# A change to a kernel

A Trainium2 kernel in Tile for eight cores. Each change is traced through the code before it is run; then its result is given, and at the end why.

## The inputs

From the reference program:

~~~python
D_MODEL = 4096
BATCH = 1
SEQ = 256
DEPTH = 1
D_MIX = D_MODEL
D_GLA = D_MIX // 2
D_S5 = D_MIX - D_GLA
GLA_HEADS = 4
GLA_DK_TOTAL = D_GLA // 2
GLA_DK = GLA_DK_TOTAL // GLA_HEADS
GLA_DV = D_GLA // GLA_HEADS
GLA_GATE_RANK = 16
GLA_GATE_TAU = 16.0
GLA_CHUNK = 64
S5_GROUP = 16
S5_GROUPS = D_S5 // S5_GROUP
S5_STATE = 64
S5_DT_MIN = 1e-3
S5_DT_MAX = 1e-1
DEEPNORM_ALPHA = (2.0 * DEPTH) ** 0.25
DEEPNORM_BETA = (8.0 * DEPTH) ** -0.25
NORM_EPS = 1e-5
SPLIT_IDX = (
    GLA_DK_TOTAL,
    2 * GLA_DK_TOTAL,
    2 * GLA_DK_TOTAL + D_GLA,
    2 * GLA_DK_TOTAL + D_GLA + GLA_GATE_RANK,
    2 * GLA_DK_TOTAL + 2 * D_GLA + GLA_GATE_RANK,
    2 * GLA_DK_TOTAL + 2 * D_GLA + GLA_GATE_RANK + D_S5,
)
D_IN = 2 * GLA_DK_TOTAL + 2 * D_GLA + GLA_GATE_RANK + 2 * D_S5
kernel_name = 'hymba_gla_s5_deepnorm_adaln'
_first_inputs = setup_float32
_narrow_inputs = setup_float32
~~~

The reference program's inputs, by name, type and shape, before any split over the cores:

~~~text
x: bfloat16 [1, 256, 4096]
c: bfloat16 [1, 4096]
w_ada: bfloat16 [1, 4096, 12288]
b_ada: bfloat16 [1, 12288]
w_in: bfloat16 [1, 4096, 10256]
w_gla_gate: bfloat16 [1, 16, 1024]
b_gla_gate: bfloat16 [1, 1024]
gla_norm_g: bfloat16 [1, 512]
s5_lambda_re: bfloat16 [1, 128, 64]
s5_lambda_im: bfloat16 [1, 128, 64]
s5_log_dt: bfloat16 [1, 128]
s5_b_re: bfloat16 [1, 128, 64, 16]
s5_b_im: bfloat16 [1, 128, 64, 16]
s5_c_re: bfloat16 [1, 128, 16, 64]
s5_c_im: bfloat16 [1, 128, 16, 64]
s5_d: bfloat16 [1, 2048]
w_glu: bfloat16 [1, 2048, 2048]
b_glu: bfloat16 [1, 2048]
w_out: bfloat16 [1, 4096, 4096]
ln_g: bfloat16 [1, 4096]
ln_b: bfloat16 [1, 4096]
~~~

## The kernel

This version passes the check below.

~~~python
import math
from concourse import mybir
import concourse.bass as bass
from concourse.libnrt import PhysicalAddress, get_dma_mask_from_physical
from concourse.replica_groups import logical_to_physical_core_id
BF = mybir.dt.bfloat16
F32 = mybir.dt.float32
ALU = mybir.AluOpType
ACT = mybir.ActivationFunctionType
ALL8 = ("core_a", "core_b", "hbm")
HEAD = ("core_a", "core_b")
ALPHA = 2.0 ** 0.25
EPS = 1e-5
TWO_PI = 2.0 * math.pi
C1 = 6.28125
C2 = TWO_PI - C1
MAGIC = 12582912.0
DEPTH = 4
def input_shard_spec():
    return {
        "x": (None, None, ALL8),
        "w_out": (None, None, ALL8),
        "w_glu": (None, None, ALL8),
        "b_glu": (None, ALL8),
        "ln_g": (None, ALL8),
        "ln_b": (None, ALL8),
        "s5_lambda_re": (None, ALL8, None),
        "s5_lambda_im": (None, ALL8, None),
        "s5_log_dt": (None, ALL8),
        "s5_b_re": (None, ALL8, None, None),
        "s5_b_im": (None, ALL8, None, None),
        "s5_c_re": (None, ALL8, None, None),
        "s5_c_im": (None, ALL8, None, None),
        "s5_d": (None, ALL8),
        "w_gla_gate": (None, None, HEAD),
        "b_gla_gate": (None, HEAD),
        "gla_norm_g": (None, "hbm"),
    }
def kernel(tc, ins, outs):
    nc = tc.nc
    V, S, G, PE, SP = nc.vector, nc.scalar, nc.gpsimd, nc.tensor, nc.sync
    pid = nc.partition_id()
    out = outs[0]
    from contextlib import ExitStack
    ET = mybir.EngineType
    with ExitStack() as es:
        sb = es.enter_context(tc.sbuf_pool(name="sb", bufs=1))
        wp = es.enter_context(tc.sbuf_pool(name="wp", bufs=14))
        ps = es.enter_context(tc.psum_pool(name="ps", bufs=1))
        pscr = es.enter_context(tc.psum_pool(name="pscr", bufs=2))
        def T(shape, dt, name):
            return sb.tile(shape, dt, name=name)
        def bank(tag, dt=F32):
            n = 512 if dt == F32 else 1024
            return ps.tile([128, n], dt, name="pb_" + tag, tag=tag)
        def scr(dt=F32):
            n = 512 if dt == F32 else 1024
            return pscr.tile([128, n], dt, name="scr_" + ("f" if dt == F32 else "b"), tag="scr")
        xT_all = T([128, 8, 1088], BF, "xT_all")
        modA = [T([128, 8, 2], F32, f"modA{j}") for j in range(4)]
        qk2 = T([128, 2, 512], BF, "qk2")
        y_all = T([128, 8, 2, 256], BF, "y_all")
        ss_all = T([128, 8, 2], F32, "ss_all")
        st_all = [T([128, 8, 6 + 6 * t], F32, f"st_all{t}") for t in range(2)]
        shared = [xT_all, *modA, qk2, y_all, ss_all, *st_all]
        xTf = xT_all[:]
        og_all = xTf[:, :, 0:512]
        os_all = xTf[:, :, 512:1024]
        og_v = og_all.rearrange("p r (a b) -> p r a b", a=2)
        os_v = os_all.rearrange("p r (a b) -> p r a b", a=2)
        yf = y_all[:].rearrange("p r a b -> p r (a b)")
        fin = [yf, og_all]
        NG = 4 + 10
        cc = es.enter_context(tc.collective(replica_groups=[list(range(8))],
                                            shared_outs=[t[:] for t in shared], sems=NG))
        sems = iter(cc.sems)
        es.enter_context(tc.manual_schedule(engines={ET.PE, ET.DVE, ET.Activation, ET.SP, ET.Pool}))
        def gather(dst, src_ap):
            sem = next(sems)
            inc = cc.remote_dma_broadcast_einops(dst, src_ap, remote_sem=sem, repeat="R p f -> S p R f")
            cc.wait_inc(sem, inc, acquire=[dst])
        def send(dst, src, sem, arm, to):
            node = arm.node_id_4
            dp = logical_to_physical_core_id(arm.logical - arm.logical % 8 + to, node)
            mask = get_dma_mask_from_physical(arm.pa.phys, dp)
            pa = PhysicalAddress.from_phys(dp)
            cc.remote_dma(dst, src, remote_sem=sem, pid=pa.pnc, routing_id=arm.pa.rid, dma_engine_mask=mask)
        def incoming(arm, frm):
            node = arm.node_id_4
            sp = logical_to_physical_core_id(arm.logical - arm.logical % 8 + frm, node)
            return get_dma_mask_from_physical(sp, arm.pa.phys).bit_count()
        def gather_to_0(dst, src):
            sem = next(sems)
            for arm in tc.SwitchCoreId([ET.Pool], n=512):
                rank = arm.logical % 8
                send(dst[:, rank, :], src, sem, arm, 0)
                if rank == 0:
                    cc.wait_inc(sem, sum(incoming(arm, q) for q in range(8)), acquire=[dst])
        loads = []
        def ld(o, i):
            h = o.shape[1] // 2
            ld1(o[:, 0:h, :], i[:, 0:h, :])
            ld1(o[:, h:2 * h, :], i[:, h:2 * h, :])
        def ld1(o, i):
            bi = SP.dma_start(out=o, in_=i)
            if len(loads) >= DEPTH:
                tc.add_manual_dep(bi.ins, loads[-DEPTH].ins.name,
                                  mybir.DependencyInfo(mybir.DependencyClass.Sync, mybir.DependencyReason.DATA),
                                  reason="throttle")
            loads.append(bi)
            return bi
        ones_f = T([128, 128], F32, "ones_f")
        V.memset(ones_f[:], 1.0)
        ident_f = T([128, 128], F32, "ident_f")
        G.affine_select(out=ident_f[:], in_=ones_f[:], pattern=[[-1, 128]], compare_op=ALU.is_equal, fill=0.0,
                        base=0, channel_multiplier=1)
        ident = T([128, 128], BF, "ident")
        V.tensor_copy(ident[:], ident_f[:])
        ones_b = T([128, 1], BF, "ones_b")
        V.memset(ones_b[:], 1.0)
        w_ada, w_in, b_ada = ins["w_ada"], ins["w_in"], ins["b_ada"]
        ada_rows = w_ada[0].rearrange("(p k) n -> p k n", p=128)
        def load_ada(j, q):
            off = (pid // 4) * 4096 + (pid % 4) * 256 + 1024 * j
            t = wp.tile([128, 8, 256], BF, name="w")
            ld(t[:], ada_rows[:, 8 * q:8 * q + 8, bass.ds(off, 256)])
            return t
        def load_win(j, off, n):
            t = wp.tile([128, 8, 256], BF, name="w")
            ld(t[:], w_in[0, 1024 * j:1024 * j + 1024, bass.ds(off, n)].rearrange("(k p) n -> p k n", p=128))
            return t
        OQK = (pid % 2) * 1024 + (pid // 2) * 256
        OV = 2048 + pid * 256
        OZG = 4112 + pid * 256
        OU = 4112 + 2048 + pid * 256
        OZS = 4112 + 4096 + pid * 256
        xN = T([128, 2, 512], BF, "xN")
        SP.dma_start(out=xN[:], in_=ins["x"][0].rearrange("(t p) d -> p t d", p=128))
        xTo = T([128, 1088], BF, "xTo")
        SP.dma_start(out=xTo[:, 1024:1088].rearrange("p (a n) -> p a n", a=4),
                     in_=w_in[0, bass.ds(pid * 512, 512), 4096:4112].rearrange("(a p) n -> p a n", p=128))
        warm = T([128, 2], F32, "warm")
        S.activation(warm[:, 0:1], ones_f[:, 0:1], ACT.Tanh)
        c_t = T([128, 32], BF, "c_t")
        SP.dma_start(out=c_t[:], in_=ins["c"][0].rearrange("(p k) -> p k", p=128))
        prm = T([8, 3, 128], BF, "prm")
        ldt8 = T([8, 2], BF, "ldt8")
        b_t = T([128, 2, 8, 16], BF, "b_t")
        cn = T([128, 2, 2, 64], BF, "cn")
        bad = T([1, 4, 256], BF, "bad")
        ada_w = {0: [load_ada(0, 0)]}
        S.dma_start(out=prm[:, 0, :], in_=ins["s5_lambda_re"][0].rearrange("(j e) p -> j (e p)", e=2))
        S.dma_start(out=prm[:, 1, :], in_=ins["s5_lambda_im"][0].rearrange("(j e) p -> j (e p)", e=2))
        S.dma_start(out=ldt8[:], in_=ins["s5_log_dt"][0].rearrange("(j e) -> j e", e=2))
        ada_w[0].append(load_ada(0, 1))
        S.dma_start(out=cn[:, 0], in_=ins["s5_c_re"][0].rearrange("(f g) h p -> (g h) f p", f=2))
        S.dma_start(out=cn[:, 1], in_=ins["s5_c_im"][0].rearrange("(f g) h p -> (g h) f p", f=2))
        ada_w[0].append(load_ada(0, 2))
        bsrc = b_ada[0].rearrange("(g j r n) -> g j r n", j=4, r=4, n=256)
        SP.dma_start(out=bad[:], in_=bsrc[bass.ds(pid // 4, 1), :, bass.ds(pid % 4, 1), :].rearrange("g j r n -> g j (r n)"))
        ada_w[0].append(load_ada(0, 3))
        SP.dma_start(out=b_t[:, 0], in_=ins["s5_b_re"][0].rearrange("(j e) p h -> (e p) j h", e=2))
        SP.dma_start(out=b_t[:, 1], in_=ins["s5_b_im"][0].rearrange("(j e) p h -> (e p) j h", e=2))
        win = {0: [load_win(0, OU, 256)]}
        col = T([128, 4, 2], BF, "col")
        for n, nm in enumerate(("s5_d", "b_glu", "b_gla_gate", "gla_norm_g")):
            SP.dma_start(out=col[:, n, :], in_=ins[nm][0].rearrange("(f q) -> q f", f=2))
        ada_w[1] = [load_ada(1, q) for q in range(4)]
        win[0] += [load_win(0, o, 256) for o in (OQK, OV, OZG)]
        mhalf = T([128, 2], F32, "mhalf")
        V.memset(mhalf[:], -0.5)
        mask = T([128, 128], F32, "mask")
        G.affine_select(out=mask[:], in_=ones_f[:], pattern=[[1, 128]], compare_op=ALU.is_ge, fill=0.0,
                        base=0, channel_multiplier=-1)
        V.memset(mask[0:64, 64:128], 0.0)
        m4 = T([128, 4], F32, "m4")
        V.memset(m4[:], 0.0)
        for j4 in range(4):
            V.memset(m4[32 * j4:32 * j4 + 32, j4:j4 + 1], 1.0)
        nvec = T([128, 32], F32, "nvec")
        G.iota(nvec[:], [[1, 32]], base=0, channel_multiplier=0, allow_small_or_imprecise_dtypes=True)
        seg = T([128, 8, 64], F32, "seg")
        V.memset(seg[:], 1.0)
        V.memset(seg[:, :, 0:1], 0.0)
        s5o = {}
        for nm, shape in (("CA", [128, 2, 8, 9, 32]), ("KT", [128, 2, 8, 128])):
            s5o[nm] = T(shape, BF, nm)
            G.memset(s5o[nm][:], 0.0)
        wgg = T([128, 256], BF, "wgg")
        G.memset(wgg[:], 0.0)
        glT = T([128, 256], BF, "glT")
        G.memset(glT[:], 0.0)
        s5o["W"] = T([128, 2, 2, 8, 128], BF, "W")
        def silu_parts(dst, z, tmp):
            S.activation(tmp, z, ACT.Tanh, scale=0.5)
            V.scalar_tensor_tensor(dst, tmp, 1.0, z, ALU.add, ALU.mult)
        ct = T([128, 32], F32, "ct")
        S.activation(ct[:], c_t[:], ACT.Tanh, scale=0.5)
        pt = scr(BF)
        ptv = pt[:].rearrange("p (a b) -> p a b", a=4)
        for i in range(4):
            for t in range(2):
                PE.transpose(ptv[:, i, 128 * t:128 * t + 128], xN[:, t, 128 * i:128 * i + 128], ident[:])
        V.tensor_copy(xTo[:, 0:1024], pt[:])
        gather(xTf, xTo[:])
        cf = T([128, 32], F32, "cf")
        V.tensor_scalar(cf[:], c_t[:], 0.5, None, ALU.mult)
        sc = T([128, 32], BF, "sc")
        V.scalar_tensor_tensor(sc[:], ct[:], 1.0, cf[:], ALU.add, ALU.mult)
        hT = T([128, 32, 256], BF, "hT")
        xTv = [xT_all[:, kt // 4, 256 * (kt % 4):256 * (kt % 4) + 256] for kt in range(32)]
        gw = [xT_all[:, kt // 4, 1024 + 16 * (kt % 4):1040 + 16 * (kt % 4)] for kt in range(32)]
        prep_cm = tc.sbuf_pool(name="prep", bufs=1)
        prep_pool = prep_cm.__enter__()
        prep = s5_prep(tc, nc, T, prep_pool, scr, dict(prm=prm, ldt8=ldt8, b_t=b_t, cn=cn, ident=ident, ident_f=ident_f,
                                                       nvec=nvec, col=col, out=s5o))
        def step(n=1):
            for _ in range(n):
                next(prep, None)
        def gemv(j):
            pm = bank("b5")
            first = True
            for ctile in range(2):
                PE.matmul(pm[:, ctile:ctile + 1], bad[:, j, 128 * ctile:128 * ctile + 128], ones_b[0:1, 0:1],
                          start=first, stop=False, skip_group_check=True)
                first = False
            for q in range(4):
                for k in range(8):
                    for ctile in range(2):
                        PE.matmul(pm[:, ctile:ctile + 1], ada_w[j][q][:, k, 128 * ctile:128 * ctile + 128],
                                  sc[:, 8 * q + k:8 * q + k + 1], start=False, stop=(q == 3 and k == 7),
                                  skip_group_check=True)
            ms = T([128, 2], F32, f"ms{j}")
            S.copy(ms[:], pm[:, 0:2])
            gather(modA[j][:], ms[:])
        def make_h(j):
            s1 = T([128, 8], F32, f"s1_{j}")
            V.tensor_scalar(s1[:], modA[j][:, 4:8, :].rearrange("p r c -> p (r c)"), 1.0, None, ALU.add)
            sh = modA[j][:, 0:4, :].rearrange("p r c -> p (r c)")
            for i in range(8):
                kt = 8 * j + i
                if i % 2 == 1:
                    S.activation(hT[:, kt, :], xTv[kt], ACT.Identity, scale=s1[:, i:i + 1], bias=sh[:, i:i + 1])
                else:
                    V.tensor_scalar(hT[:, kt, :], xTv[kt], s1[:, i:i + 1], sh[:, i:i + 1], ALU.mult, ALU.add)
        p_u = bank("b0")
        p_qk = bank("b1")
        p_v = bank("b2")
        p_g = bank("b3")
        p_zg = bank("b4")
        def acc_T(pb, w, j, ks=range(8)):
            pv = pb[:].rearrange("p (a b) -> p a b", a=2)
            for k in ks:
                kt = 8 * j + k
                for f in range(2):
                    PE.matmul(pv[:, f, :], w[:, k, 128 * f:128 * f + 128], hT[:, kt, :],
                              start=(kt == 0 and f == 0), stop=(kt == 31), skip_group_check=True)
        def acc_v(w, j):
            for k in range(8):
                kt = 8 * j + k
                for t in range(2):
                    PE.matmul(p_v[:, 256 * t:256 * t + 256], hT[:, kt, 128 * t:128 * t + 128], w[:, k, :],
                              start=(kt == 0 and t == 0), stop=(kt == 31), skip_group_check=True)
        def acc_g(j):
            for kt in range(8 * j, 8 * j + 8):
                i = 32 * (kt % 4)
                PE.matmul(p_g[i:i + 16, 0:256], gw[kt], hT[:, kt, :], start=(kt < 4), stop=(kt >= 28),
                          skip_group_check=True, tile_position=(0, i))
        step(4)
        gemv(0)
        step(1)
        make_h(0)
        step(1)
        for i in range(4):
            SP.dma_start(out=wgg[32 * i:32 * i + 16, :], in_=ins["w_gla_gate"][0])
        win[1] = [load_win(1, OU, 256)]
        ada_w[2] = [load_ada(2, q) for q in range(4)]
        win[1] += [load_win(1, o, 256) for o in (OQK, OV, OZG)]
        badg = T([1, 512], BF, "badg")
        SP.dma_start(out=badg[:], in_=b_ada[0:1, bass.ds(pid * 512 + 8192, 512)])
        win[2] = [load_win(2, OU, 256)]
        ada_w[3] = [load_ada(3, q) for q in range(4)]
        win[2] += [load_win(2, o, 256) for o in (OQK, OV, OZG)]
        lng = T([128, 512], BF, "lng")
        SP.dma_start(out=lng[:], in_=ins["ln_g"][0:1, :].to_broadcast([128, 512]))
        lnb = T([128, 512], BF, "lnb")
        SP.dma_start(out=lnb[:], in_=ins["ln_b"][0:1, :].to_broadcast([128, 512]))
        win[3] = [load_win(3, o, 256) for o in (OU, OQK, OV, OZG)]
        for j in range(3):
            wu, wqk, wv, wzg = win[j]
            acc_T(p_u, wu, j)
            acc_g(j)
            step()
            gemv(j + 1)
            acc_T(p_qk, wqk, j)
            step()
            acc_v(wv, j)
            step()
            make_h(j + 1)
            acc_T(p_zg, wzg, j)
            step()
        step(20)
        prep_cm.__exit__(None, None, None)
        s5 = s5o
        wzs = [load_win(j, OZS, 256) for j in range(4)]
        wgl = []
        for q in range(2):
            t = wp.tile([128, 8, 256], BF, name="w")
            ld(t[:], ins["w_glu"][0, 1024 * q:1024 * q + 1024, :].rearrange("(k p) n -> p k n", p=128))
            wgl.append(t)
        wo = []
        def load_wo(q):
            t = wp.tile([128, 8, 256], BF, name="w")
            tv = t[:].rearrange("p a b -> p (a b)").rearrange("p (a b) -> p a b", a=4)
            ld(tv, ins["w_out"][0, 512 * q:512 * q + 512, :].rearrange("(k p) n -> p k n", p=128))
            wo.append(tv)
        def load_gate(q):
            t = wp.tile([128, 8, 256], BF, name="w")
            tv = t[:].rearrange("p a b -> p (a b)").rearrange("p (a b) -> p a b", a=4)
            ld(tv, ada_rows[:, 4 * q:4 * q + 4, bass.ds(pid * 512 + 8192, 512)])
            return tv
        wgt = [load_gate(q) for q in range(8)]
        for q in range(8):
            load_wo(q)
        late = es.enter_context(tc.sbuf_pool(name="late", bufs=1))
        rot = es.enter_context(tc.sbuf_pool(name="rot", bufs=8))
        def T(shape, dt, name):
            return late.tile(shape, dt, name=name)
        def X(name, shape=(128, 512)):
            return rot.tile(list(shape), F32, name=name, tag="x")
        wu, wqk, wv, wzg = win[3]
        acc_g(3)
        for i in range(4):
            S.copy(glT[32 * i:32 * i + 16, :], p_g[32 * i:32 * i + 16, 0:256])
        S.activation(warm[:, 0:1], mhalf[:, 0:1], ACT.Softplus)
        nbg = T([128, 2], F32, "nbg")
        V.tensor_scalar(nbg[:], s5["colf"][:, 2, :], -1.0, None, ALU.mult)
        acc_T(p_u, wu, 3)
        uT = T([128, 2, 256], BF, "uT")
        uTf = uT[:].rearrange("p a b -> p (a b)")
        V.tensor_copy(uTf, p_u[:])
        uz = T([128, 4, 512], BF, "uz")
        for j4 in range(4):
            V.tensor_scalar(uz[:, j4, :], uTf, m4[:, j4:j4 + 1], None, ALU.mult)
        pl = scr()
        for d in range(2):
            PE.matmul(pl[:, 256 * d:256 * d + 256], wgg[:, 128 * d:128 * d + 128], glT[:], start=(d == 0), stop=True,
                      skip_group_check=True)
        la = X("la")
        for d in range(2):
            S.activation(la[:, 256 * d:256 * d + 256], pl[:, 256 * d:256 * d + 256], ACT.Softplus, scale=-1.0,
                         bias=nbg[:, d:d + 1])
        acc_T(p_qk, wqk, 3)
        qks = T([128, 512], BF, "qks")
        V.tensor_copy(qks[:], p_qk[:])
        qsem = next(sems)
        for arm in tc.SwitchCoreId([ET.Pool], n=512):
            rank = arm.logical % 8
            for to in (rank, rank ^ 1):
                send(qk2[:, rank % 2, :], qks[:], qsem, arm, to)
            cc.wait_inc(qsem, incoming(arm, rank) + incoming(arm, rank ^ 1), acquire=[qk2[:]])
        bc = X("bc", [128, 8, 64])
        bcf = bc[:].rearrange("p a b -> p (a b)")
        V.tensor_tensor_scan(bcf, seg[:].rearrange("p a b -> p (a b)"), la[:], 0.0, ALU.mult, ALU.add)
        bd = X("bd", [128, 8, 64])
        V.tensor_tensor(bd[:], bc[:, :, 63:64].to_broadcast([128, 8, 64]), bc[:], ALU.subtract)
        eb = T([128, 512], F32, "eb")
        ei = T([128, 512], F32, "ei")
        ee = T([128, 512], F32, "ee")
        el = T([128, 8], F32, "el")
        S.activation(ei[:], bcf, ACT.Exp, scale=1.0 / 16)
        S.activation(eb[:], bcf, ACT.Exp, scale=-1.0 / 16)
        S.activation(ee[:], bd[:].rearrange("p a b -> p (a b)"), ACT.Exp, scale=-1.0 / 16)
        S.activation(el[:], bc[:, :, 63], ACT.Exp, scale=-1.0 / 16)
        P = bank("b0")
        Pv = P[:].rearrange("p (r j c) -> p r j c", r=2, j=8)
        first = True
        for j in range(8):
            ft, j4 = j // 4, j % 4
            ur = uz[:, j4, 256 * ft:256 * ft + 256].rearrange("p (c s) -> p c s", s=8)
            for r in range(2):
                for s in range(8):
                    PE.matmul(Pv[:, r, j, :], s5["W"][:, ft, r, 7 - s, :], ur[:, :, s], start=first, stop=(s == 7),
                              skip_group_check=True)
                    first = False
        acc_v(wv, 3)
        vN = T([128, 2, 256], BF, "vN")
        S.copy(vN[:].rearrange("p a b -> p (a b)"), p_v[:])
        S.activation(warm[:, 1:2], el[:, 0:1], ACT.Gelu_apprx_tanh)
        Y = bank("b1")
        Yv = Y[:].rearrange("p (f c i) -> p f c i", f=2, c=32)
        uv = uT[:].rearrange("p f (c i) -> p f c i", i=8)
        first = True
        for ft in range(2):
            for tau in range(8):
                PE.matmul(Yv[:, ft, :, tau:8], s5["KT"][:, ft, tau, :], uv[:, ft, :, 0:8 - tau], start=first,
                          stop=False, skip_group_check=True)
                first = False
        cosb = s5["cosc"][:].unsqueeze(1).to_broadcast([128, 2, 256])
        Pf = P[:].rearrange("p (r n) -> p r n", r=2)
        t1 = X("s5t1", [128, 2, 256])
        t2 = X("s5t2", [128, 2, 256])
        sinc = s5["sinc"]
        V.tensor_tensor(t1[:], Pf, cosb, ALU.mult)
        V.tensor_tensor(t2[:, 0, :], Pf[:, 1, :], sinc[:], ALU.mult)
        V.tensor_tensor(t2[:, 1, :], Pf[:, 0, :], sinc[:], ALU.mult)
        V.tensor_tensor(t1[:, 0, :], t1[:, 0, :], t2[:, 0, :], ALU.add)
        V.tensor_tensor(t1[:, 1, :], t1[:, 1, :], t2[:, 1, :], ALU.subtract)
        R = X("s5R", [128, 2, 256])
        V.tensor_tensor_scan(R[:].rearrange("p r n -> p (r n)"), s5["dec"][:].rearrange("p r n -> p (r n)"),
                             t1[:].rearrange("p r n -> p (r n)"), 0.0, ALU.mult, ALU.add)
        t3 = X("s5t3", [128, 2, 256])
        V.tensor_tensor(t3[:], R[:], cosb, ALU.mult)
        V.tensor_tensor(t2[:, 0, :], R[:, 1, :], sinc[:], ALU.mult)
        V.tensor_tensor(t2[:, 1, :], R[:, 0, :], sinc[:], ALU.mult)
        St = T([128, 2, 8, 32], BF, "s5S")
        Sf = St[:].rearrange("p r j c -> p r (j c)")
        V.tensor_tensor(Sf[:, 0, :], t3[:, 0, :], t2[:, 0, :], ALU.subtract)
        V.tensor_tensor(Sf[:, 1, :], t3[:, 1, :], t2[:, 1, :], ALU.add)
        acc_T(p_zg, wzg, 3)
        p_zs = bank("b3")
        acc_T(p_zs, wzs[0], 0)
        for i in range(8):
            for j in range(8):
                ft, j4 = j // 4, j % 4
                for r in range(2):
                    PE.matmul(Yv[32 * j4:32 * j4 + 32, ft, 1:32, i], s5["CA"][:, r, j, i + 1, :], St[:, r, j, 0:31],
                              start=False, stop=(i == 7 and r == 1), skip_group_check=True,
                              tile_position=(0, 32 * j4))
        yT = T([128, 512], BF, "yT")
        S.activation(yT[:], Y[:], ACT.Gelu_apprx_tanh)
        gather(yf, yT[:])
        qd = T([128, 512], BF, "qd")
        ki = T([128, 512], BF, "ki")
        ke = T([128, 512], BF, "ke")
        V.tensor_tensor(ke[:], qk2[:, 1, :], ee[:], ALU.mult)
        V.tensor_tensor(ki[:], qk2[:, 1, :], ei[:], ALU.mult)
        V.scalar_tensor_tensor(qd[:], qk2[:, 0, :], 1.0 / 16, eb[:], ALU.mult, ALU.mult)
        pk = scr(BF)
        for t in range(2):
            for d in range(2):
                PE.transpose(pk[:, 256 * t + 128 * d:256 * t + 128 * d + 128], ke[:, 256 * d + 128 * t:256 * d + 128 * t + 128],
                             ident[:])
        keN = T([128, 2, 256], BF, "keN")
        S.copy(keN[:].rearrange("p a b -> p (a b)"), pk[:, 0:512])
        pa = scr()
        for t in range(2):
            for d in range(2):
                o = 256 * d + 128 * t
                PE.matmul(pa[:, 128 * t:128 * t + 128], ki[:, o:o + 128], qd[:, o:o + 128],
                          start=(t == 0 and d == 0), stop=(d == 1), skip_group_check=True)
        at = T([128, 2, 128], BF, "at")
        V.tensor_tensor(at[:], pa[:, 0:256].rearrange("p (t i) -> p t i", t=2),
                        mask[:].unsqueeze(1).to_broadcast([128, 2, 128]), ALU.mult)
        acc_T(p_zs, wzs[1], 1)
        tz = X("tz")
        zg = T([128, 512], F32, "zg")
        Sf32, Sb = [], []
        po = None
        for c in range(3):
            r0 = 64 * (c % 2)
            pU = scr()
            for d in range(2):
                PE.matmul(pU[:, 256 * d:256 * d + 256], keN[r0:r0 + 64, c // 2, 128 * d:128 * d + 128],
                          vN[r0:r0 + 64, c // 2, :], start=(d == 0), stop=True, skip_group_check=True)
            sf = T([128, 2, 256], F32, f"Sf{c}")
            sbb = T([128, 2, 256], BF, f"Sb{c}")
            if c == 0:
                V.tensor_copy(sf[:].rearrange("p a b -> p (a b)"), pU[:])
            else:
                for d in range(2):
                    V.scalar_tensor_tensor(sf[:, d, :], Sf32[-1][:, d, :], el[:, 4 * d + c:4 * d + c + 1],
                                           pU[:, 256 * d:256 * d + 256], ALU.mult, ALU.add)
            V.tensor_copy(sbb[:].rearrange("p a b -> p (a b)"), sf[:].rearrange("p a b -> p (a b)"))
            Sf32.append(sf)
            Sb.append(sbb)
            if c == 0:
                po = bank("b2")
                first = True
                for e in range(2):
                    for t in range(2):
                        PE.matmul(po[:, 256 * e + 128 * t:256 * e + 128 * t + 128], vN[:, t, 128 * e:128 * e + 128], at[:, t, :],
                                  start=first, stop=False, skip_group_check=True)
                        first = False
                S.activation(tz[:], p_zg[:], ACT.Tanh, scale=0.5)
                acc_T(p_zs, wzs[2], 2, range(0, 4))
            else:
                for e in range(2):
                    for d in range(2):
                        PE.matmul(po[:, 256 * e + 64 * c:256 * e + 64 * c + 64], Sb[c - 1][:, d, 128 * e:128 * e + 128],
                                  qd[:, 256 * d + 64 * c:256 * d + 64 * c + 64], start=False, stop=(d == 1),
                                  skip_group_check=True)
                acc_T(p_zs, wzs[1 + c], 1 + c, range(4, 8) if c == 1 else range(0, 4))
        V.scalar_tensor_tensor(zg[:], tz[:], 1.0, p_zg[:], ALU.add, ALU.mult)
        c = 3
        for e in range(2):
            for d in range(2):
                PE.matmul(po[:, 256 * e + 64 * c:256 * e + 64 * c + 64], Sb[c - 1][:, d, 128 * e:128 * e + 128],
                          qd[:, 256 * d + 64 * c:256 * d + 64 * c + 64], start=False, stop=(d == 1),
                          skip_group_check=True)
        osq = T([128, 512], BF, "osq")
        S.activation(osq[:], po[:], ACT.Square)
        acc_T(p_zs, wzs[3], 3, range(4, 8))
        pss = scr()
        first = True
        for t in range(2):
            for e in range(2):
                PE.matmul(pss[:, t:t + 1], osq[:, 256 * e + 128 * t:256 * e + 128 * t + 128], ones_b[:, 0:1],
                          start=first, stop=(e == 1), skip_group_check=True)
                first = False
        ssl = T([128, 2], F32, "ssl")
        V.tensor_copy(ssl[:], pss[:, 0:2])
        gather(ss_all[:], ssl[:])
        gnh = T([128, 2], F32, "gnh")
        V.tensor_scalar(gnh[:], s5["colf"][:, 3, :], 0.5, None, ALU.mult)
        og = X("og", [128, 2, 256])
        for e in range(2):
            V.scalar_tensor_tensor(og[:, e, :], zg[:, 256 * e:256 * e + 256], gnh[:, e:e + 1],
                                   po[:, 256 * e:256 * e + 256], ALU.mult, ALU.mult)
        zs = T([128, 512], F32, "zs")
        tz2 = X("tz2")
        silu_parts(zs[:], p_zs[:], tz2[:])
        pgt = bank("b5")
        def gate(qs):
            first = qs[0] == 0
            if first:
                for ctile in range(4):
                    PE.matmul(pgt[:, ctile:ctile + 1], badg[:, 128 * ctile:128 * ctile + 128], ones_b[0:1, 0:1],
                              start=first, stop=False, skip_group_check=True)
                    first = False
            for q in qs:
                for k in range(4):
                    for ctile in range(4):
                        PE.matmul(pgt[:, ctile:ctile + 1], wgt[q][:, k, 128 * ctile:128 * ctile + 128],
                                  sc[:, 4 * q + k:4 * q + k + 1], start=False, stop=(q == 7 and k == 3),
                                  skip_group_check=True)
        pgl = bank("b0")
        first = True
        for q in range(2):
            for k in range(8):
                kt = 8 * q + k
                for f in range(2):
                    PE.matmul(pgl[:, 256 * f:256 * f + 256], wgl[q][:, k, 128 * f:128 * f + 128],
                              y_all[:, kt // 2, kt % 2, :], start=first, stop=(kt == 15), skip_group_check=True)
                    first = False
        bgh = T([128, 2], F32, "bgh")
        V.tensor_scalar(bgh[:], s5["colf"][:, 1, :], 0.5, None, ALU.mult)
        gt = X("gt")
        for f in range(2):
            S.activation(gt[:, 256 * f:256 * f + 256], pgl[:, 256 * f:256 * f + 256], ACT.Tanh, scale=0.5,
                         bias=bgh[:, f:f + 1])
        ssh = T([128, 2, 2], F32, "ssh")
        V.tensor_copy(ssh[:], ss_all[:, bass.ds((pid // 2) * 2, 2), :])
        rs = T([128, 2], F32, "rs")
        V.tensor_tensor(rs[:], ssh[:, 0, :], ssh[:, 1, :], ALU.add)
        V.tensor_scalar(rs[:], rs[:], 1.0 / 512, EPS, ALU.mult, ALU.add)
        G.tensor_tensor(rs[:], rs[:], mhalf[:], ALU.pow)
        dg = T([128, 2, 128], F32, "dg")
        prs = scr()
        for t in range(2):
            V.tensor_scalar(dg[:, t, :], ident_f[:], rs[:, t:t + 1], None, ALU.mult)
            PE.matmul(prs[:, 128 * t:128 * t + 128], ones_f[:], dg[:, t, :], start=(t == 0), stop=True,
                      skip_group_check=True)
        ogb = T([128, 2, 256], BF, "ogb")
        V.tensor_tensor(ogb[:], og[:], prs[:, 0:256].unsqueeze(1).to_broadcast([128, 2, 256]), ALU.mult)
        gather(og_all, ogb[:].rearrange("p e t -> p (e t)"))
        V.scalar_tensor_tensor(gt[:], gt[:], 1.0, yT[:], ALU.add, ALU.mult)
        osb = T([128, 512], BF, "osb")
        V.scalar_tensor_tensor(osb[:], gt[:], 0.25, zs[:], ALU.mult, ALU.mult)
        gather(os_all, osb[:])
        gate(range(0, 4))
        pm = [bank("b2"), bank("b3")]
        def proj(kt, t, lo=0, n=512):
            src = og_v if kt < 16 else os_v
            k2 = kt % 16
            PE.matmul(pm[t][:, lo:lo + n], src[:, k2 // 2, k2 % 2, 128 * t:128 * t + 128], wo[kt // 4][:, kt % 4, lo:lo + n],
                      start=(kt == 0), stop=(kt == 31), skip_group_check=True)
        for kt in range(16):
            for t in range(2):
                proj(kt, t)
            if kt % 4 == 3:
                gate([4 + kt // 4])
        gc = T([128, 4], F32, "gc")
        V.tensor_copy(gc[:], pgt[:, 0:4])
        gdg = X("gdg", [128, 4, 128])
        for ctile in range(4):
            V.tensor_scalar(gdg[:, ctile, :], ident_f[:], gc[:, ctile:ctile + 1], None, ALU.mult)
        gb = T([128, 512], F32, "gb")
        r = [X("r0"), X("r1")]
        rg = [X("rg0"), X("rg1")]
        st = [T([128, 6 + 6 * t], F32, f"st{t}") for t in range(2)]
        lngn = X("lngn")
        V.tensor_scalar(lngn[:], lng[:], -1.0, None, ALU.mult)
        mv = T([128, 2, 2], F32, "mv")
        rstd = T([128, 2], F32, "rstd")
        yo = T([128, 2, 512], BF, "yo")
        def resid(t, lo, n, so):
            c = slice(lo, lo + n)
            V.tensor_tensor(r[t][:, c], pm[t][:, c], gb[:, c], ALU.mult)
            V.scalar_tensor_tensor(r[t][:, c], xN[:, t, c], ALPHA, r[t][:, c], ALU.mult, ALU.add)
            V.bn_stats(st[t][:, so:so + 6], r[t][:, c])
        def aggr(t):
            V.bn_aggr(mv[:, t, :], st_all[t][:].rearrange("p r s -> p (r s)"))
            V.tensor_scalar(rstd[:, t:t + 1], mv[:, t, 1:2], EPS, None, ALU.add)
            G.tensor_tensor(rstd[:, t:t + 1], rstd[:, t:t + 1], mhalf[:, 0:1], ALU.pow)
        def normed(t):
            V.scalar_tensor_tensor(rg[t][:], lngn[:], mv[:, t, 0:1], rg[t][:], ALU.mult, ALU.add)
            V.scalar_tensor_tensor(yo[:, t, :], rg[t][:], rstd[:, t:t + 1], lnb[:], ALU.mult, ALU.add)
            gather_to_0(fin[t], yo[:, t, :])
        for kt in range(16, 32):
            proj(kt, 0)
            if kt == 22:
                pgb = scr()
                for ctile in range(4):
                    PE.matmul(pgb[:, 128 * ctile:128 * ctile + 128], ones_f[:], gdg[:, ctile, :], start=(ctile == 0),
                              stop=True, skip_group_check=True)
                S.copy(gb[:], pgb[:])
        resid(0, 0, 512, 0)
        gather(st_all[0][:], st[0][:])
        for h in range(2):
            for kt in range(16, 32):
                proj(kt, 1, 256 * h, 256)
        V.tensor_tensor(rg[0][:], r[0][:], lng[:], ALU.mult)
        resid(1, 0, 256, 0)
        aggr(0)
        resid(1, 256, 256, 6)
        gather(st_all[1][:], st[1][:])
        normed(0)
        V.tensor_tensor(rg[1][:], r[1][:], lng[:], ALU.mult)
        aggr(1)
        normed(1)
        for t in range(2):
            SP.dma_start(out=out[0, 128 * t:128 * t + 128, :].rearrange("p (r n) -> p r n", r=8), in_=fin[t])
def s5_prep(tc, nc, T_out, prep, scr, a):
    def T(shape, dt, name):
        return prep.tile(shape, dt, name=name)
    V, S, G, PE = nc.vector, nc.scalar, nc.gpsimd, nc.tensor
    ident, ident_f, nvec, o = a["ident"], a["ident_f"], a["nvec"], a["out"]
    prm, ldt8, b_t, cn = a["prm"], a["ldt8"], a["b_t"], a["cn"]
    BAs = [prep.tile([128, 8, 4, 2, 16], BF, name=f"BA{i}") for i in range(4)]
    for t in BAs:
        G.memset(t[:], 0.0)
    V.tensor_copy(prm[:, 2, :].rearrange("p (e q) -> p e q", e=2), ldt8[:].unsqueeze(2).to_broadcast([8, 2, 64]))
    pp = scr(BF)
    for n in range(3):
        PE.transpose(pp[:, 8 * n:8 * n + 8], prm[:, n, :], ident[0:8, 0:8])
    pr = T([128, 3, 8], F32, "pr")
    V.tensor_copy(pr[:].rearrange("p a b -> p (a b)"), pp[:, 0:24])
    lr, li = pr[:, 0, :], pr[:, 1, :]
    dt = T([128, 8], F32, "dt")
    S.activation(dt[:], pr[:, 2, :], ACT.Exp)
    zr = T([128, 8], F32, "zr")
    zi = T([128, 8], F32, "zi")
    V.tensor_tensor(zr[:], lr, dt[:], ALU.mult)
    V.tensor_tensor(zi[:], li, dt[:], ALU.mult)
    def reduce_angle(dst, x, k, shift):
        if shift:
            V.tensor_scalar(dst, x, shift, None, ALU.add)
            x = dst
        V.tensor_scalar(k, x, 1.0 / TWO_PI, MAGIC, ALU.mult, ALU.add)
        V.tensor_scalar(k, k, MAGIC, None, ALU.subtract)
        V.scalar_tensor_tensor(dst, k, -C1, x, ALU.mult, ALU.add)
        V.scalar_tensor_tensor(dst, k, -C2, dst, ALU.mult, ALU.add)
        V.tensor_scalar(dst, dst, 3.1415925, -3.1415925, ALU.min, ALU.max)
    yield
    k8 = T([128, 8], F32, "k8")
    r1 = T([128, 8], F32, "r1")
    reduce_angle(r1[:], zi[:], k8[:], 0.0)
    ph = T([128, 8], F32, "ph")
    V.tensor_scalar(ph[:], r1[:], 8.0, None, ALU.mult)
    reduce_angle(ph[:], ph[:], k8[:], 0.0)
    N1 = 72
    ang = T([128, N1 + 256], F32, "ang")
    nb = nvec[:, 0:9].unsqueeze(1).to_broadcast([128, 8, 9])
    cb = nvec[:, 0:32].unsqueeze(1).to_broadcast([128, 8, 32])
    V.tensor_tensor(ang[:, 0:N1].rearrange("p (j n) -> p j n", j=8), r1[:].unsqueeze(2).to_broadcast([128, 8, 9]), nb, ALU.mult)
    V.tensor_tensor(ang[:, N1:N1 + 256].rearrange("p (j n) -> p j n", j=8), ph[:].unsqueeze(2).to_broadcast([128, 8, 32]),
                    cb, ALU.mult)
    kk = T([128, N1 + 256], F32, "kk")
    sn = T_out([128, N1 + 256], F32, "sn")
    cs = T_out([128, N1 + 256], F32, "cs")
    reduce_angle(sn[:], ang[:], kk[:], 0.0)
    yield
    reduce_angle(cs[:], ang[:], kk[:], math.pi / 2)
    mg = T([128, 8, 9], F32, "mg")
    V.tensor_tensor(mg[:], zr[:].unsqueeze(2).to_broadcast([128, 8, 9]), nb, ALU.mult)
    S.activation(mg[:], mg[:], ACT.Exp)
    yield
    S.activation(sn[:], sn[:], ACT.Sin)
    S.activation(cs[:], cs[:], ACT.Sin)
    o["cosc"], o["sinc"] = _View(cs[:, N1:N1 + 256]), _View(sn[:, N1:N1 + 256])
    al = T([128, 8, 9], F32, "al")
    be = T([128, 8, 9], F32, "be")
    V.tensor_tensor(al[:], mg[:], cs[:, 0:N1].rearrange("p (j n) -> p j n", j=8), ALU.mult)
    V.tensor_tensor(be[:], mg[:], sn[:, 0:N1].rearrange("p (j n) -> p j n", j=8), ALU.mult)
    dec = T_out([128, 2, 8, 32], F32, "dec")
    V.tensor_copy(dec[:].rearrange("p r j c -> p r j c"),
                  mg[:, :, 8:9].unsqueeze(1).to_broadcast([128, 2, 8, 32]))
    V.memset(dec[:].rearrange("p r j c -> p (r j) c")[:, :, 0:1], 0.0)
    o["dec"] = _View(dec[:].rearrange("p r j c -> p r (j c)"))
    cd = T([128, 4, 2, 64], BF, "cd")
    V.tensor_copy(cd[:], cn[:].rearrange("p a b c -> p (a b) c").unsqueeze(2).to_broadcast([128, 4, 2, 64]))
    yield
    pc = scr(BF)
    for n in range(4):
        PE.transpose(pc[:, 128 * n:128 * n + 128], cd[:, n].rearrange("p a b -> p (a b)"), ident[:])
    Cc = T([128, 16, 16], F32, "Cc")
    pcv = pc[:, 0:512].rearrange("p (n e h) -> p n e h", n=16, e=2)
    for e in range(2):
        V.tensor_copy(Cc[64 * e:64 * e + 64], pcv[64 * e:64 * e + 64, :, e, :])
    Cn = T([128, 16, 16], F32, "Cn")
    V.tensor_scalar(Cn[:], Cc[:], -1.0, None, ALU.mult)
    nr = T([128, 8], F32, "nr")
    V.tensor_scalar(nr[:], al[:, :, 1], 1.0, None, ALU.subtract)
    ni = be[:, :, 1]
    den = T([128, 8], F32, "den")
    tA = T([128, 8], F32, "tA")
    V.tensor_tensor(den[:], lr, lr, ALU.mult)
    V.tensor_tensor(tA[:], li, li, ALU.mult)
    V.tensor_tensor(den[:], den[:], tA[:], ALU.add)
    V.reciprocal(den[:], den[:])
    f = T([128, 2, 8], F32, "f")
    V.tensor_tensor(f[:, 0, :], nr[:], lr, ALU.mult)
    V.tensor_tensor(tA[:], ni, li, ALU.mult)
    V.tensor_tensor(f[:, 0, :], f[:, 0, :], tA[:], ALU.add)
    V.tensor_tensor(f[:, 0, :], f[:, 0, :], den[:], ALU.mult)
    V.tensor_tensor(f[:, 1, :], ni, lr, ALU.mult)
    V.tensor_tensor(tA[:], nr[:], li, ALU.mult)
    V.tensor_tensor(f[:, 1, :], f[:, 1, :], tA[:], ALU.subtract)
    V.tensor_tensor(f[:, 1, :], f[:, 1, :], den[:], ALU.mult)
    yield
    colf = T_out([128, 4, 2], F32, "colf")
    V.tensor_copy(colf[:], a["col"][:])
    o["colf"] = colf
    frb = f[:, 0, :].unsqueeze(2).to_broadcast([128, 8, 16])
    fib = f[:, 1, :].unsqueeze(2).to_broadcast([128, 8, 16])
    bb = T([128, 2, 8, 16], F32, "bb")
    tB = T([128, 8, 16], F32, "tB")
    V.tensor_tensor(bb[:, 0], b_t[:, 0], frb, ALU.mult)
    V.tensor_tensor(tB[:], b_t[:, 1], fib, ALU.mult)
    V.tensor_tensor(bb[:, 0], bb[:, 0], tB[:], ALU.subtract)
    V.tensor_tensor(bb[:, 1], b_t[:, 1], frb, ALU.mult)
    V.tensor_tensor(tB[:], b_t[:, 0], fib, ALU.mult)
    V.tensor_tensor(bb[:, 1], bb[:, 1], tB[:], ALU.add)
    B2b = T([128, 16, 2, 16], BF, "B2b")
    V.memset(B2b[:], 0.0)
    bbv = bb[:].rearrange("p r j h -> p (r j) h")
    for e in range(2):
        V.tensor_copy(B2b[64 * e:64 * e + 64, :, e, :], bbv[64 * e:64 * e + 64])
    B2f = B2b[:].rearrange("p n e h -> p n (e h)")
    CA, KT, W = o["CA"], o["KT"], o["W"]
    sh8 = [128, 4, 8, 16]
    pend = None
    for ft in range(2):
        js = slice(4 * ft, 4 * ft + 4)
        ab = al[:, js, 0:8].unsqueeze(3).to_broadcast(sh8)
        bb_ = be[:, js, 0:8].unsqueeze(3).to_broadcast(sh8)
        bre = bb[:, 0, js, :].unsqueeze(2).to_broadcast(sh8)
        bim = bb[:, 1, js, :].unsqueeze(2).to_broadcast(sh8)
        for r, (x, y, op) in enumerate(((bre, bim, ALU.subtract), (bim, bre, ALU.add))):
            yield
            u1 = prep.tile(sh8, F32, name="u1")
            u2 = prep.tile(sh8, F32, name="u2")
            V.tensor_tensor(u1[:], x, ab, ALU.mult)
            V.tensor_tensor(u2[:], y, bb_, ALU.mult)
            BA = BAs[2 * ft + r]
            for e in range(2):
                q = slice(64 * e, 64 * e + 64)
                V.tensor_tensor(BA[q, :, :, e, :].rearrange("p n j h -> p j n h"), u1[q], u2[q], op)
            if pend is not None:
                pend()
            def pend(ft=ft, r=r, BA=BA):
                pw = scr(BF)
                for n in range(8):
                    PE.transpose(pw[:, 128 * n:128 * n + 128], BA[:, n].rearrange("p j e h -> p (j e h)"), ident[:])
                S.copy(W[:, ft, r].rearrange("p n q -> p (n q)"), pw[:])
    sh9 = [128, 4, 9, 16]
    for ft in range(2):
        js = slice(4 * ft, 4 * ft + 4)
        ab = al[:, js, :].unsqueeze(3).to_broadcast(sh9)
        bb_ = be[:, js, :].unsqueeze(3).to_broadcast(sh9)
        cre, cnre = Cc[:, 4 * ft:4 * ft + 4, :], Cn[:, 4 * ft:4 * ft + 4, :]
        cnim = Cn[:, 8 + 4 * ft:8 + 4 * ft + 4, :]
        for r, (x, y) in enumerate(((cre, cnim), (cnim, cnre))):
            yield
            u1 = prep.tile(sh9, F32, name="v1")
            u2 = prep.tile(sh9, F32, name="v2")
            V.tensor_tensor(u1[:], x.unsqueeze(2).to_broadcast(sh9), ab, ALU.mult)
            V.tensor_tensor(u2[:], y.unsqueeze(2).to_broadcast(sh9), bb_, ALU.mult)
            for e in range(2):
                q = slice(64 * e, 64 * e + 64)
                V.tensor_tensor(CA[q, r, js, :, 16 * e:16 * e + 16], u1[q], u2[q], ALU.add)
            if pend is not None:
                pend()
                pend = None
    yield
    pk = scr()
    for j in range(8):
        ft, j4 = j // 4, j % 4
        for r in range(2):
            PE.matmul(pk[32 * j4:32 * j4 + 32, 256 * ft:256 * ft + 256], B2f[:, 8 * r + j, :],
                      CA[:, r, j, 0:8, :].rearrange("p n h -> p (n h)"), start=(ft == 0 and r == 0), stop=(r == 1),
                      skip_group_check=True, tile_position=(0, 32 * j4))
    for j4 in range(4):
        S.copy(KT[32 * j4:32 * j4 + 32, :, :, 32 * j4:32 * j4 + 32],
               pk[32 * j4:32 * j4 + 32, :].rearrange("p (f t h) -> p f t h", f=2, t=8))
    for ft in range(2):
        V.scalar_tensor_tensor(KT[:, ft, 0, :], ident_f[:], colf[:, 0, ft:ft + 1], KT[:, ft, 0, :], ALU.mult, ALU.add)
class _View:
    def __init__(self, ap):
        self.ap = ap
    def __getitem__(self, key):
        if key == slice(None):
            return self.ap
        return self.ap[key]
~~~

## The check

Each version is built for the chip and then run in the instruction-level simulator with its race detector on. The run must end, and the outputs must be finite and agree with the reference within bounds. A version can fail by a data race, a semaphore race, a deadlock, NaN or inf, wrong values, a read of memory that it has not written, or a refusal by the build. The simulator fills memory that was never written with NaN and refuses most reads of bytes that still belong to an earlier tile. Tile gives a tile its slot at its first write; tiles of one tag take their slots in the order in which the code first writes them, while other ready work may be reordered; a deadlock over slots is found when the kernel is built.

## Change 1, to the kernel above

~~~diff
--- before.py
+++ after.py
@@ -167,7 +167,7 @@
             SP.dma_start(out=col[:, n, :], in_=ins[nm][0].rearrange("(f q) -> q f", f=2))
         ada_w[1] = [load_ada(1, q) for q in range(4)]
         win[0] += [load_win(0, o, 256) for o in (OQK, OV, OZG)]
-        mhalf = T([128, 2], F32, "mhalf")
+        mhalf = T([128, 8], F32, "mhalf")
         V.memset(mhalf[:], -0.5)
         mask = T([128, 128], F32, "mask")
         G.affine_select(out=mask[:], in_=ones_f[:], pattern=[[1, 128]], compare_op=ALU.is_ge, fill=0.0,
@@ -513,10 +513,11 @@
         gather(ss_all[:], ssl[:])
         gnh = T([128, 2], F32, "gnh")
         V.tensor_scalar(gnh[:], s5["colf"][:, 3, :], 0.5, None, ALU.mult)
-        og = X("og", [128, 2, 256])
+        ogb = T([128, 2, 256], BF, "ogb")
         for e in range(2):
-            V.scalar_tensor_tensor(og[:, e, :], zg[:, 256 * e:256 * e + 256], gnh[:, e:e + 1],
+            V.scalar_tensor_tensor(ogb[:, e, :], zg[:, 256 * e:256 * e + 256], gnh[:, e:e + 1],
                                    po[:, 256 * e:256 * e + 256], ALU.mult, ALU.mult)
+        gather(og_all, ogb[:].rearrange("p e t -> p (e t)"))
         zs = T([128, 512], F32, "zs")
         tz2 = X("tz2")
         silu_parts(zs[:], p_zs[:], tz2[:])
@@ -549,43 +550,51 @@
         for f in range(2):
             S.activation(gt[:, 256 * f:256 * f + 256], pgl[:, 256 * f:256 * f + 256], ACT.Tanh, scale=0.5,
                          bias=bgh[:, f:f + 1])
-        ssh = T([128, 2, 2], F32, "ssh")
-        V.tensor_copy(ssh[:], ss_all[:, bass.ds((pid // 2) * 2, 2), :])
-        rs = T([128, 2], F32, "rs")
-        V.tensor_tensor(rs[:], ssh[:, 0, :], ssh[:, 1, :], ALU.add)
-        V.tensor_scalar(rs[:], rs[:], 1.0 / 512, EPS, ALU.mult, ALU.add)
-        G.tensor_tensor(rs[:], rs[:], mhalf[:], ALU.pow)
-        dg = T([128, 2, 128], F32, "dg")
-        prs = scr()
-        for t in range(2):
-            V.tensor_scalar(dg[:, t, :], ident_f[:], rs[:, t:t + 1], None, ALU.mult)
-            PE.matmul(prs[:, 128 * t:128 * t + 128], ones_f[:], dg[:, t, :], start=(t == 0), stop=True,
-                      skip_group_check=True)
-        ogb = T([128, 2, 256], BF, "ogb")
-        V.tensor_tensor(ogb[:], og[:], prs[:, 0:256].unsqueeze(1).to_broadcast([128, 2, 256]), ALU.mult)
-        gather(og_all, ogb[:].rearrange("p e t -> p (e t)"))
         V.scalar_tensor_tensor(gt[:], gt[:], 1.0, yT[:], ALU.add, ALU.mult)
         osb = T([128, 512], BF, "osb")
         V.scalar_tensor_tensor(osb[:], gt[:], 0.25, zs[:], ALU.mult, ALU.mult)
         gather(os_all, osb[:])
+        rs = T([128, 4, 2], F32, "rs")
+        ssp = ss_all[:].rearrange("p (h b) t -> p h b t", b=2)
+        V.tensor_tensor(rs[:], ssp[:, :, 0, :], ssp[:, :, 1, :], ALU.add)
+        V.tensor_scalar(rs[:], rs[:], 1.0 / 512, EPS, ALU.mult, ALU.add)
+        G.tensor_tensor(rs[:].rearrange("p h t -> p (h t)"), rs[:].rearrange("p h t -> p (h t)"), mhalf[:], ALU.pow)
         gate(range(0, 4))
-        pm = [bank("b2"), bank("b3")]
-        def proj(kt, t, lo=0, n=512):
+        def proj(pm, kt, t, start, stop, lo=0, n=512):
             src = og_v if kt < 16 else os_v
             k2 = kt % 16
-            PE.matmul(pm[t][:, lo:lo + n], src[:, k2 // 2, k2 % 2, 128 * t:128 * t + 128], wo[kt // 4][:, kt % 4, lo:lo + n],
-                      start=(kt == 0), stop=(kt == 31), skip_group_check=True)
-        for kt in range(16):
+            PE.matmul(pm[:, lo:lo + n], src[:, k2 // 2, k2 % 2, 128 * t:128 * t + 128], wo[kt // 4][:, kt % 4, lo:lo + n],
+                      start=start, stop=stop, skip_group_check=True)
+        acc = [T([128, 512], F32, f"acc{t}") for t in range(2)]
+        heads = (("b1", "b4"), ("b2", "b0"))
+        for h in range(4):
             for t in range(2):
-                proj(kt, t)
-            if kt % 4 == 3:
-                gate([4 + kt // 4])
+                ph = bank(heads[h % 2][t])
+                for kt in range(4 * h, 4 * h + 4):
+                    proj(ph, kt, t, kt == 4 * h, kt == 4 * h + 3)
+                if h == 0:
+                    V.tensor_scalar(acc[t][:], ph[:], rs[:, h, t:t + 1], None, ALU.mult)
+                else:
+                    V.scalar_tensor_tensor(acc[t][:], ph[:], rs[:, h, t:t + 1], acc[t][:], ALU.mult, ALU.add)
+            gate([4 + h])
         gc = T([128, 4], F32, "gc")
         V.tensor_copy(gc[:], pgt[:, 0:4])
         gdg = X("gdg", [128, 4, 128])
         for ctile in range(4):
             V.tensor_scalar(gdg[:, ctile, :], ident_f[:], gc[:, ctile:ctile + 1], None, ALU.mult)
         gb = T([128, 512], F32, "gb")
+        pm = [bank("b3"), bank("b1")]
+        for kt in range(16, 20):
+            for t in range(2):
+                proj(pm[t], kt, t, kt == 16, False)
+        pgb = scr()
+        for ctile in range(4):
+            PE.matmul(pgb[:, 128 * ctile:128 * ctile + 128], ones_f[:], gdg[:, ctile, :], start=(ctile == 0),
+                      stop=True, skip_group_check=True)
+        S.copy(gb[:], pgb[:])
+        for t in range(2):
+            V.tensor_tensor(acc[t][:], acc[t][:], gb[:], ALU.mult)
+            V.scalar_tensor_tensor(acc[t][:], xN[:, t, :], ALPHA, acc[t][:], ALU.mult, ALU.add)
         r = [X("r0"), X("r1")]
         rg = [X("rg0"), X("rg1")]
         st = [T([128, 6 + 6 * t], F32, f"st{t}") for t in range(2)]
@@ -597,7 +606,7 @@
         def resid(t, lo, n, so):
             c = slice(lo, lo + n)
             V.tensor_tensor(r[t][:, c], pm[t][:, c], gb[:, c], ALU.mult)
-            V.scalar_tensor_tensor(r[t][:, c], xN[:, t, c], ALPHA, r[t][:, c], ALU.mult, ALU.add)
+            V.tensor_tensor(r[t][:, c], r[t][:, c], acc[t][:, c], ALU.add)
             V.bn_stats(st[t][:, so:so + 6], r[t][:, c])
         def aggr(t):
             V.bn_aggr(mv[:, t, :], st_all[t][:].rearrange("p r s -> p (r s)"))
@@ -607,30 +616,25 @@
             V.scalar_tensor_tensor(rg[t][:], lngn[:], mv[:, t, 0:1], rg[t][:], ALU.mult, ALU.add)
             V.scalar_tensor_tensor(yo[:, t, :], rg[t][:], rstd[:, t:t + 1], lnb[:], ALU.mult, ALU.add)
             gather_to_0(fin[t], yo[:, t, :])
-        for kt in range(16, 32):
-            proj(kt, 0)
-            if kt == 22:
-                pgb = scr()
-                for ctile in range(4):
-                    PE.matmul(pgb[:, 128 * ctile:128 * ctile + 128], ones_f[:], gdg[:, ctile, :], start=(ctile == 0),
-                              stop=True, skip_group_check=True)
-                S.copy(gb[:], pgb[:])
+        for kt in range(20, 32):
+            proj(pm[0], kt, 0, False, kt == 31)
         resid(0, 0, 512, 0)
         gather(st_all[0][:], st[0][:])
         for h in range(2):
-            for kt in range(16, 32):
-                proj(kt, 1, 256 * h, 256)
+            for kt in range(20, 32):
+                proj(pm[1], kt, 1, False, kt == 31, 256 * h, 256)
         V.tensor_tensor(rg[0][:], r[0][:], lng[:], ALU.mult)
+        aggr(0)
         resid(1, 0, 256, 0)
-        aggr(0)
         resid(1, 256, 256, 6)
         gather(st_all[1][:], st[1][:])
         normed(0)
         V.tensor_tensor(rg[1][:], r[1][:], lng[:], ALU.mult)
         aggr(1)
         normed(1)
-        for t in range(2):
-            SP.dma_start(out=out[0, 128 * t:128 * t + 128, :].rearrange("p (r n) -> p r n", r=8), in_=fin[t])
+        with tc.If(pid < 1):
+            for t in range(2):
+                SP.dma_start(out=out[0, 128 * t:128 * t + 128, :].rearrange("p (r n) -> p r n", r=8), in_=fin[t])
 def s5_prep(tc, nc, T_out, prep, scr, a):
     def T(shape, dt, name):
         return prep.tile(shape, dt, name=name)
~~~

### Trace

1. The hunks in order.
 - `mhalf` grows from [128, 2] to [128, 8].
 - `og` (rot tag "x", fp32) goes. `ogb` (bf16, late pool) is written directly from `zg`, `gnh` and `po`, and `gather(og_all, ...)` moves up, in front of `zs`.
 - `ssh`, `dg`, `prs` and the normalising multiply go. `rs` becomes [128, 4, 2], made from all of `ss_all`, after `gather(os_all, ...)`.
 - `proj` takes a bank. Each head h gets its own PSUM tile on b1/b4 or b2/b0, scaled into `acc[t]` (two new fp32 tiles). `pm` moves to b3 and b1.
 - `pgb` moves after kt 16..19; gate and residual are folded into `acc`.
 - `resid` adds `acc`; kt 20..31 remain for the last loops; `aggr(0)` moves ahead of `resid(1, 0, ...)`.
 - The output DMA is put under `tc.If(pid < 1)`.

2. Algebra of the delayed norm. `proj` reads `src[:, k2 // 2, k2 % 2, ...]`, so kt = 4h..4h+3 reads ranks 2h and 2h+1. Head 0 is kt 0..3, ranks 0 and 1; head 2 is kt 8..11, ranks 4 and 5; head 3 is kt 12..15, ranks 6 and 7. `OV = 2048 + pid * 256` with 512 value columns per head gives the same pairing. `ssp` splits rank as (h b), so `rs[:, h, t]` sums ranks 2h and 2h+1, divides by 512, adds EPS and takes the power -0.5. `pss[:, t:t+1]` has token 128t+p on partition p, and `ph` also has tokens on partitions, so `rs[:, h, t:t+1]` is the right per-partition scalar. The scale is constant over the contraction of one head, so moving it past the matmul is exact apart from rounding. `ogb` is still rounded to bf16 once, with the same relative error.

3. Residual algebra. `acc` becomes acc*gb + ALPHA*x, then `r` = pm*gb + acc. That equals gb*(heads + S5 part) + ALPHA*x, as before. `pm` holds only kt 16..31: 16..19 in the joint loop, 20..31 later. No kt is missed or doubled.

4. PSUM start flags. Each `ph` starts at kt == 4h with one full 512-column matmul, and the next three accumulate. `pm[1]` starts at kt 16 over all 512 columns; afterwards the halves 0:256 and 256:512 both run with start False. Does any second start clear a live group? `gate([4 + h])` writes b5 with start False, and `pgb` starts in a scr bank. The Trainium skill's PSUM page states that a start clears bits only in its own bank, so no live sum is lost.

5. Bank reuse, tags with one buffer. h=0 takes b1 (after `Y`, last read by the `yT` activation) and b4 (after `p_zg`, read by `tz` and `zg`). h=1 takes b2 (after `po`, read by `osq` and both `ogb` writes) and b0 (after `pgl`, read by `gt`). h=2 returns to b1/b4 after the two `acc` operations of h=0; h=3 to b2/b0 after h=1. `pm[0]` takes b3 after `silu_parts` has read `p_zs`; `pm[1]` takes b1 after the h=2, t=0 `acc` read. Every last reader is written before the next first writer, and these are six banks plus two scr banks, as before.

6. Can the PE and DVE wait on each other? PE at h=2 needs the h=0 `acc` reads; those need h=0 matmuls and `rs`. `rs` needs the Pool pow, which sits behind `gather(os_all, ...)`. That gather needs `osb`, from `gt`, `yT` and `zs`; DVE writes `osb` before the `rs` operations, and nothing in it uses `rs` or a `ph`. PE at `pgb` needs `gdg`, hence `gc` after `gate([7])` and the h=3 `acc` operations, all of which need only earlier PE work. DVE at `acc*gb` needs the ACT copy of `pgb`. There is no cycle.

7. Weight slots, 14. Counting from win[3]: win[3] is 0..3, `wzs` 4..7, `wgl` 8..9, `wgt` 10..17, `wo` 18..25. `wo[0]` needs a slot such as that of `wzs[0]`; `wo[6]` and `wo[7]` those of `wgt[0]` and `wgt[1]`, consumed by `gate(range(0, 4))` before any `proj`. Head h uses `wo[h]` only. This closes.

8. Rot slots, 8. With `og` gone the late live tiles are `gt`, `gdg`, `lngn`, `r0`, `r1`, `rg0`, `rg1`: seven at most, and older ones have their readers earlier. No stall is left unresolved.

9. The earlier `og_all` send. `og_all` is columns 0:512 of `xT_all`, which `make_h` reads on every core. Before, `ogb` needed `ss_all` through `prs`, so data from all cores preceded the send. Now `ogb` needs only local values and the pair exchange. Can a fast core overwrite a slow core's `xT_all` during its `make_h(3)`?
 The send still follows `gather(yf, ...)` and `gather(ss_all[:], ssl[:])`. Inside `gather_to_0` and the `qsem` block, `cc.wait_inc` sits in arms of `SwitchCoreId([ET.Pool])`, so these waits are Pool instructions, and `manual_schedule` names Pool. The Pool queue thus passes the full `ss_all` wait before issuing the og broadcast.
 The slow core's `ssl` comes after its PE consumed all of hT 24..31 (`acc_T(p_u, wu, 3)`), hence after all DVE and ACT reads of `xT_all[..., 0:1024]`. The later `gw` reads use columns 1024 up. Ordered.

10. Reuse of shared tiles at the end. `fin[1]` is `og_all` on core 0; senders need `st_all[1]`, which needs core 0's `resid(1, ...)`, after its matmuls kt 16..31. The og reads precede those on PE, and the Trainium skill says that matmuls complete in program order. `fin[0]` is `y_all`, whose readers (the `pgl` matmuls) precede core 0's `st[0]`. Semaphores: xT 1, modA 4, qsem 1, y, ss, og, os, two st, two fin make 14 = `NG`.

11. `aggr(0)` earlier. DVE now waits for the `st_all[0]` gather before `resid(1, ...)`. That gather needs only `resid(0, ...)` on every core, which precedes it on each. Pool order is st0 gather, pow, st1 gather. No cross-core cycle.

12. Space in bytes per partition. sb comes to about 88096 and wp to 14 × 4096 = 57344, 145440 together. late with `acc` (+4096) and without `dg` and `ssh` (−1056) comes to about 44928; rot is 16384. The total is 206752 against about 208 KiB = 212992, about 6.1 KiB free.

13. Operand legality. `acc` operations have one PSUM input (`ph`), one SBUF tensor and an SBUF scalar; the Trainium skill allows one PSUM input on VectorE. The Pool pow takes SBUF [128, 8] on both sides, and `mhalf` is memset over all eight columns. `rs` and `ssp` slices are both [128, 4, 2], at partition 0.

14. The `tc.If`. `pid < 1` selects the core that owns the gathered output: `gather_to_0` sends to 0, and `pid` indexes 0..7 in the column offsets. Do the other cores leave `out` unwritten? Yes. In the earlier version their `fin` tiles held no gathered result (y and og data), and that version passed, so their `out` was not compared with the reference. Whether an unwritten copy is inspected for finiteness does not show in the printed lines. Both tiles read on core 0 are acquired by its rank 0 waits.

15. Weighing. No fault was found. The riskiest new access is the og broadcast into `xT_all` without a data dependence on `ss_all`; the Pool-side wait of `gather(ss_all[:], ssl[:])` closes it. A residual doubt is the conditional output on cores 1..7. The forecast is a pass.

Verdict before the run: it passes the check (chance of passing: 82 in 100).

### Result

The version failed with a data race.

~~~text
concourse.bass_interp.WorkerRaceCondition: Worker process crashed during simulation: 1 (exit code 1), 2 (exit code 1), 3 (exit code 1), 4 (exit code 1), 5 (exit code 1), 6 (exit code 1)
Worker 1 raised bass_rust.RaceCondition: Multi-core race on xT_all_113: prior op issued by core 0, current op issued by core 6 (detected on core 0)
WRITE(xT_all_113) without proper synchronization with prior op READ(xT_all_113) which is core 0 DVE instruction #126, but this WRITE is only synchronized with core 0 DVE instructions through #122.
Prior Instruction I-1054 : DVE TensorScalarPtr wait:S[DVE_88]>=125 out=[dt.bfloat16@hT_241_set+6144:[[8192, 128], [1, 256]]] in=[dt.bfloat16@xT_all_113_set+6528:[[8704, 128], [1, 256]], dt.float32@s1_3_1052_set:[[8, 128], [1, 1]], dt.float32@modA3_117_set:[[16, 128], [1, 1]]] op0=AluOpType.mult reverse0=False op1=AluOpType.add reverse1=False apply_transpose=False is_tensor_scalar_addr=False is_scalar_tensor_tensor=False is_tensor_tensor_scan=False negate_second_output=False  update:S[DVE_88]++1 layer=timed_kernel
Current Instruction I-3236 :  PL RemoteDMABroadcastHostgenTriggerAnt wait:S[DVE_88]>=166 out=[dt.bfloat16@xT_all_113_set:[[8704, 128], [1088, 8], [1, 512]]] in=[dt.bfloat16@ogb_3233_set:[[512, 128], [1, 512]]] contiguous_bytes=1024 remote_sem=109 remote_sem_name=collective_8_88 local_sem_update=SyncUpdate(sync_type='semaphore', id=129, ant_name='DMAHOSTGEN2_88', update_mode='sem-add-imm', update_value=16, update_reg=None) src_stride_d=0 src_stride_i=262144 src_stride_j=0 dst_stride_s=2176 dst_stride_i=262144 dst_stride_j=0 dim_i=128 dim_j=1 dst_shared=False cce=0 cce_dtype=0 replica_group_size [cut]
Prior Instruction Traceback:
File "kernel.py", line 299, in kernel
make_h(j + 1)
File "kernel.py", line 245, in make_h
V.tensor_scalar(hT[:, kt, :], xTv[kt], s1[:, i:i + 1], sh[:, i:i + 1], ALU.mult, ALU.add)
~~~

## Trying a fix

Core 6's og broadcast writes columns 0:512 of every rank in core 0's `xT_all`, while I-1054, core 0's DVE read for hT offset 6144 = 24 × 256 (kt 24, `make_h(3)`), is #126 and the write is ordered only through #122. The printed wait for 166 is on `DVE_88`, the counter that makes `ogb`; the line is cut later. `ogb` now needs no `ss_all`. Step 9 relied on `cc.wait_inc` holding Pool, but by default it executes nothing. Moving `gather(og_all, ...)` ahead of the `ss_all` read set this off. A repair that keeps og in `xT_all` must hold the send until every core has passed `make_h(3)`. Each core's `yT` follows `uT`, hence all p_u matmuls over hT 24..31; waiting on Pool for the y gather suffices and keeps og early. The os send already follows `y_all` through `gt`.

~~~diff
--- before.py
+++ after.py
@@ -76,8 +76,8 @@
         sems = iter(cc.sems)
         es.enter_context(tc.manual_schedule(engines={ET.PE, ET.DVE, ET.Activation, ET.SP, ET.Pool}))
-        def gather(dst, src_ap):
+        def gather(dst, src_ap, block=False):
             sem = next(sems)
             inc = cc.remote_dma_broadcast_einops(dst, src_ap, remote_sem=sem, repeat="R p f -> S p R f")
-            cc.wait_inc(sem, inc, acquire=[dst])
+            cc.wait_inc(sem, inc, acquire=[dst], block_collective=block)
         def send(dst, src, sem, arm, to):
             node = arm.node_id_4
@@ -430,5 +430,5 @@
         yT = T([128, 512], BF, "yT")
         S.activation(yT[:], Y[:], ACT.Gelu_apprx_tanh)
-        gather(yf, yT[:])
+        gather(yf, yT[:], block=True)
         qd = T([128, 512], BF, "qd")
         ki = T([128, 512], BF, "ki")
~~~

The Pool wait for all eight `yT` broadcasts now precedes the og send, and each such broadcast follows that core's DVE and ACT reads of `xT_all` through PE. Every core sends its y before it waits, so no cycle arises; tiles, banks and the semaphore count stay as they were. The risks are how the blocking wait combines with `acquire`, and what the race may have hidden: the output DMA under `tc.If`. They leave a moderate doubt. Chance of passing: 77 in 100.

The patched version passed the check.

The run confirms that a Pool wait on the y gather gives the og send its missing order; it is a cure, though the patched version was not run on a chip. "writes columns 0:512 of every rank" is too wide: the pattern spans eight ranks, but core 6's og fills rank 6 only. The wait also holds the ss send, which did not need it; blocking at the ss gather would likely serve too.

## Why change 1 failed

The rule is a settled fact about the tools: a default `cc.wait_inc` itself executes nothing; it delays this core's later accesses to the buffers in `acquire=`. Before the change, `ogb` needed `prs`, hence `rs`, `ssh` and `ss_all`, whose count required every core's `ssl`.

On a chip no printed line shows harm, the send coming much work after its own core's `make_h(3)`, though nothing orders it after core 0's; as far as shown, only the checker objects.

The trace in hindsight. Step 9 asked the right question and closed it wrongly: "The Pool queue thus passes the full `ss_all` wait before issuing the og broadcast." Its premise, "so these waits are Pool instructions", is false inside the arms of `SwitchCoreId` as outside them, unless `block_collective=True` is given. Listing what `ogb` reads, as the same step began to do, shows only local data and the pair exchange after the modA gathers, so nothing from core 0 in that stretch reaches core 6's send.

Step 11 does not rest on that error: its Pool order is that of the sends and the pow as the code issues them, and its DVE wait rests on data, since `aggr(0)` itself reads `st_all[0]`, the acquired buffer, and needs only each core's earlier `resid(0, ...)`. Step 15 rests on step 9 and falls with it. Its doubt about `tc.If(pid < 1)` was no fault: the patched version leaves it alone and passed.

To carry over. When a change removes the data dependence in front of a broadcast into a reused shared buffer, check that the send, or something it depends on, still reads or writes a buffer acquired by a wait whose count needs a send from every receiving core, made after that core's last read of the old bytes, or follows a blocking wait for such a count; a default `cc.wait_inc` executes nothing itself and need not hold a send when neither the send nor anything it depends on touches the buffer it acquires.
